# Hybrid forward pass: RWKV, sparse, memory and cross attention, and MLPs

A Trainium2 kernel in Tile, and a series of changes to it. Each change is traced through the code, then its result is given.

The kernel computes a first block with an RWKV mixer, block-sparse attention and memory attention, then further mixers, cross attention and MLP layers over 512 tokens of width 1024. Weights come from HBM through `wpool` and are split into high and low `F32R` parts, so that each projection product is three matmuls accumulated in PSUM; the Vector and Scalar engines evacuate it, and with GpSimd they normalise and gate. Most working data lies in 2 KiB-per-partition pages whose tags are bound by name in `role`, and each `space` opens a pool, so that these pools share SBUF over time. Python generators fix the order in which the stages are written. Tile derives the semaphores from reads and writes, and a page waits for a slot of its tag.

## The inputs

The reference program's inputs, by name, type and shape:

~~~text
x: float32 [1, 512, 1024]
mem: float32 [1, 256, 1024]
norm_in_g: float32 [1, 1024]
w_in: float32 [1, 1024, 3596]
rwkv_mu: float32 [1, 2176]
rwkv_w0: float32 [1, 512]
rwkv_w_up: float32 [1, 64, 512]
rwkv_a0: float32 [1, 512]
rwkv_a_up: float32 [1, 64, 512]
rwkv_k_k: float32 [1, 512]
rwkv_k_a: float32 [1, 512]
rwkv_r_k: float32 [1, 8, 64]
rwkv_ln_w: float32 [1, 512]
rwkv_ln_b: float32 [1, 512]
nsa_cmp_pos: float32 [1, 32, 64]
nsa_cmp_k_w1: float32 [1, 2048, 64]
nsa_cmp_k_w2: float32 [1, 64, 64]
nsa_cmp_v_w1: float32 [1, 2048, 64]
nsa_cmp_v_w2: float32 [1, 64, 64]
nsa_gate_b: float32 [1, 12]
nsa_out_g: float32 [1, 256]
mem_norm_g: float32 [1, 1024]
w_mem_kv: float32 [1, 1024, 512]
mem_out_g: float32 [1, 256]
w_out: float32 [1, 1024, 1024]
norm_final_g: float32 [1024]
mem_2: float32 [1, 256, 1024]
ev_norm_2: float32 [1, 1024]
ev_w_in_2: float32 [1, 1024, 1984]
diff_lq1_2: float32 [1, 64]
diff_lk1_2: float32 [1, 64]
diff_lq2_2: float32 [1, 64]
diff_lk2_2: float32 [1, 64]
diff_subln_2: float32 [1, 128]
mla_g_cq_2: float32 [1, 256]
mla_w_uq_2: float32 [1, 256, 768]
mla_g_ckv_2: float32 [1, 128]
mla_w_ukv_2: float32 [1, 128, 1024]
ev_w_out_2: float32 [1, 1024, 1024]
od_norm_2: float32 [1, 1024]
sb_w_in_2: float32 [1, 1024, 3072]
sb_w_out_2: float32 [1, 1024, 1024]
xa_norm_2: float32 [2, 1024]
xa_mem_norm_2: float32 [2, 1024]
xa_wq_2: float32 [2, 1024, 1024]
xa_wkv_2: float32 [2, 1024, 2048]
xa_wo_2: float32 [2, 1024, 1024]
mlp_norm_2: float32 [2, 1024]
mlp_w1_2: float32 [2, 1024, 4096]
mlp_w2_2: float32 [2, 4096, 1024]
final_norm_2: float32 [1024]
~~~

## The kernel

This version passes the check below. Parts that the changes do not touch are left out, as marked.

~~~python
import math
from collections import namedtuple
from contextlib import ExitStack, contextmanager
import numpy as np
import concourse.bass as bass
import concourse.tile as tile
from concourse import mybir
F32 = mybir.dt.float32
F32R = mybir.dt.float32r
BF16 = mybir.dt.bfloat16
AF = mybir.ActivationFunctionType
ALU = mybir.AluOpType
AX = mybir.AxisListType
P = 128
T = 512
D = 1024
NT = 4
KD = 8
CH = 64
NCH = T // CH
MASKED = -float(2.0 ** 100)
EPS = 1e-6
AHEAD = 2
CUT = 12
EARLY, EARLY0 = 30, 30
EARLY_KV = (0,)
NSA0 = 5
FF = 4096
_INS = ["x", "mem", "norm_in_g", "w_in", "rwkv_mu", "rwkv_w0", "rwkv_w_up", "rwkv_a0", "rwkv_a_up",
        "rwkv_k_k", "rwkv_k_a", "rwkv_r_k", "rwkv_ln_w", "rwkv_ln_b", "nsa_cmp_pos", "nsa_cmp_k_w1",
        "nsa_cmp_k_w2", "nsa_cmp_v_w1", "nsa_cmp_v_w2", "nsa_gate_b", "nsa_out_g", "mem_norm_g",
        "w_mem_kv", "mem_out_g", "w_out", "norm_final_g", "mem_2", "ev_norm_2", "ev_w_in_2",
        "diff_lq1_2", "diff_lk1_2", "diff_lq2_2", "diff_lk2_2", "diff_subln_2", "mla_g_cq_2",
        "mla_w_uq_2", "mla_g_ckv_2", "mla_w_ukv_2", "ev_w_out_2", "od_norm_2", "sb_w_in_2",
        "sb_w_out_2", "xa_norm_2", "xa_mem_norm_2", "xa_wq_2", "xa_wkv_2", "xa_wo_2", "mlp_norm_2",
        "mlp_w1_2", "mlp_w2_2", "final_norm_2"]
_VECS = [("rwkv_mu", 17), ("rwkv_w0", 4), ("rwkv_a0", 4), ("rwkv_k_k", 4), ("rwkv_k_a", 4),
         ("rwkv_r_k", 4), ("rwkv_ln_w", 4), ("rwkv_ln_b", 4), ("nsa_out_g", 2), ("mem_out_g", 2),
         ("norm_in_g", 8), ("mem_norm_g", 8), ("norm_final_g", 8), ("ev_norm_2", 8), ("od_norm_2", 8),
         ("diff_subln_2", 1), ("mla_g_cq_2", 2), ("mla_g_ckv_2", 1),
         ("xa_norm_2", 16), ("xa_mem_norm_2", 16), ("mlp_norm_2", 16), ("final_norm_2", 8)]
def _tables():
# ... lines 43 to 56 left out
    out["dist"] = np.where((np.arange(T)[None, :] - 3 * P) // CH <= p // CH, -np.abs(p - u) * 8.0,
                           MASKED).astype(np.float32)
    blk = 16 * np.arange(32)[None, None, :] + 31
    tt = (np.arange(NT)[None, :, None] * P + np.arange(P)[:, None, None])
    ok = (blk <= tt) & (np.arange(32)[None, None, :] < 31)
    out["cmpmask"] = ok.reshape(P, NT * 32).astype(np.float32)
    def rope(theta, h):
        inv = (np.float32(theta) ** (-np.arange(h, dtype=np.float32) / np.float32(h))).astype(np.float32)
        ang = (np.arange(T, dtype=np.float32)[:, None] * inv[None, :]).astype(np.float32).astype(np.float64)
        a = np.concatenate([np.cos(ang), np.sin(ang)], 1).astype(np.float32)
        return a.reshape(NT, P, 2 * h).transpose(1, 0, 2).reshape(P, NT * 2 * h)
    out["ropen"] = rope(500000.0, 8)
    out["ropem"] = rope(10000.0, 32)
    return out
def tile_kernel(ctx, tc, a, cst, cols, out, dbg=None):
    nc = tc.nc
    PSUM = bass.MemoryType.PSUM
    V, S, G, PE = nc.vector, nc.scalar, nc.gpsimd, nc.tensor
    NF, NX = (dbg or {}).get("npg", (17, 24))
    def tap(name, ap):
        if dbg is not None and name in dbg:
            nc.gpsimd.dma_start(out=dbg[name], in_=ap)
    const = ctx.enter_context(tc.tile_pool(name="const", bufs=1))
    small = ctx.enter_context(tc.tile_pool(name="small", bufs=4))
    wpool = ctx.enter_context(tc.tile_pool(name="wpool", bufs=2))
    pages = ctx.enter_context(tc.tile_pool(name="pages", bufs=1))
    ps_acc = ctx.enter_context(tc.tile_pool(name="ps_acc", bufs=1, space=PSUM))
    far = ctx.enter_context(tc.tile_pool(name="far", bufs=1, space=bass.MemoryType.DRAM))
    banks = ctx.enter_context(tc.tile_pool(name="banks", bufs=2, space=PSUM))
    def ps_a():
        return ps_acc.tile([P, 512], F32, name="acc", tag="acca")
    def ps_b():
        return ps_acc.tile([P, 512], F32, name="acc", tag="accb")
# ... lines 90 to 93 left out
    def ps_r():
        return banks.tile([P, 512], F32, name="psr", tag="psr")
    def ps_c():
        return banks.tile([P, 512], F32, name="psc", tag="psc")
    def ps_f():
        return banks.tile([P, 512], F32, name="psf", tag="psf")
# ... lines 100 to 103 left out
    def ps_x():
        return of(ps_r, ps_c, ps_f)
    def ps_any():
        return of(ps_r, ps_c, ps_f, acc_ps)
    def paged(pool, tag, n):
        return lambda name, dt=F32: pool.tile([P, T], dt, name=name, tag=tag, bufs=n)
    px = paged(pages, "px", 8)
    def pair(name, dt=F32):
        t_ = pages.tile([P, 2, T], dt, name=name, tag="py", bufs=10)
        return t_[:, 0], t_[:, 1]
    role = {}
    def page(kind):
        def new(name, dt=F32):
            return role[kind](name, dt)
        new.__name__ = kind
        return new
    pf, ph, pe, pe1, pet, pot, pss, psq, prb, pcs, pvs, pft, pft1, pyb, pwk, pwt, pyn, pcl, pnk, pmp, pmo, pxh, pxo = map(
        page, ("pf", "h", "e", "e1", "et", "o", "ss", "sq", "rb", "c", "vs", "ft", "ft1", "yb", "wk", "wt", "yn", "cl", "nk", "mp", "mo", "xh", "xo"))
    def pgr(name, new):
        return (new(name + "h", F32R), new(name + "l", F32R))
    def ypair(name):
        return pair(name, F32R)
    @contextmanager
    def space(name, side, *kinds, wides=0, mem=0):
        with tc.tile_pool(name=name, bufs=1, side=side, reuse_waits="tile") as pool:
            for *ks, n in kinds:
                for k in ks:
                    role[k] = paged(pool, ks[0], n)
            if wides:
                role["wide"] = lambda name: pool.tile([P, 1024], F32, name=name, tag="wide", bufs=wides)
            if mem:
                role["mem"] = lambda name: pool.tile([P, 256], F32, name=name, bufs=1)
            yield
    def second_pages():
        role.clear()
        ctx.enter_context(space("second", "left", ("pf", NX), ("h", 16), ("e", "e1", 6), ("et", 4), ("o", 4),
                                ("ss", 4), ("sq", 2), ("rb", 2), ("c", 2)))
    def wide(name):
        return role["wide"](name)
    H = (slice(0, 64), slice(64, 128))
    K = {}
    def load_const(n, new=pf):
        off, w = cols[n]
        K[n] = new("k_" + n)[:, :w] if w > P else small.tile([P, w], F32, name="k_" + n, bufs=1)
# ... lines 148 to 150 left out
    vec = const.tile([P, nvec], F32, name="vec")
    nc.scalar.dma_start(out=vec, in_=a["vecs"])
    off, w = cols["ident"]
    ident = const.tile([P, P], F32, name="ident")
# ... lines 155 to 159 left out
    def vcol(name, j=0):
        return vec[:, VO[name] + j:VO[name] + j + 1]
    ones = const.tile([P, 1], F32, name="ones")
    V.memset(ones, 1.0)
    lam = const.tile([P, 1], F32, name="lam")
    lam_init = 0.8 - 0.6 * math.exp(0.0)
    identb = const.tile([P, P], BF16, name="identb")
    maskb = {n: const.tile([P, P], BF16, name="mb_" + n) for n in ("causal", "strict", "chunk")}
    memrb = const.tile([P, 256], F32, name="memrb")
    mhalf = const.tile([P, 64], F32, name="mhalf")
    V.memset(mhalf, -0.5)
    def run(g):
        for _ in g:
            pass
    def stow(src, name):
        dst = far.tile([P, T], F32, name="far_" + name)
        nc.sync.dma_start(out=dst, in_=src)
        return dst
# ... lines 178 to 189 left out
    def wsplit(shape, loads):
        raw = wpool.tile(shape, F32, name="wraw", tag="wraw", bufs=2)
        for sel, src in loads:
            nc.sync.dma_start(out=sel(raw), in_=src)
        hi = wpool.tile(shape, F32R, name="whi", tag="whi", bufs=2)
        lo = wpool.tile(shape, F32R, name="wlo", tag="wlo", bufs=2)
        split(raw, hi, lo)
        return hi, lo
    def wunit(W, k0, nk, c0, w):
        rows = lambda k, n, c, w_: W[k * P:(k + n) * P, c:c + w_].rearrange("(k p) c -> p k c", p=P)
        if isinstance(c0, tuple):
# ... lines 201 to 203 left out
        return wsplit([P, nk, w], [(lambda r: r, rows(k0, nk, c0, w))])
    def proj_T(W, c0, w, X, evac, N=T, k0=0, bank=acc_ps, pre=()):
        nk = len(X)
        if isinstance(c0, tuple):
# ... lines 208 to 211 left out
        for c, cw in parts:
# ... lines 213 to 227 left out
            m0 += nm
    def proj_N(W, c0, w, X, evac, ntok=NT, k0=0, bank=acc_ps):
        nk = len(X)
        for c in range(0, w, 256):
            cw = min(256, w - c)
            units = [wunit(W, k0 + u, 4, c0 + c, cw) for u in range(0, nk, 4)]
            for t in range(ntok):
                acc = bank()
                ts_ = slice(t * P, (t + 1) * P)
                for kk in range(nk):
                    hi, lo = units[kk // 4]
                    xh, xl = X[kk]
                    for i, (l_, r_) in enumerate(((xh, hi), (xh, lo), (xl, hi))):
                        PE.matmul(acc[:, :cw], l_[:, ts_], r_[:, kk % 4, :], start=(kk == 0 and i == 0),
                                  stop=(kk == nk - 1 and i == 2))
                evac(t, c, cw, acc[:, :cw])
                yield
    def proj_wide(W, c0, w, X, evac):
        nk = len(X)
        accs = [bank() for bank in (acc_ps, ps_f) for _ in range(2)]
        for u in range(0, nk, 2):
            hi, lo = wunit(W, u, 2, c0, w)
            for t in range(NT):
                ts_ = slice(t * P, (t + 1) * P)
                for k in range(2):
                    xh, xl = X[u + k]
                    for i, (l_, r_) in enumerate(((xh, hi), (xh, lo), (xl, hi))):
                        PE.matmul(accs[t][:, :w], l_[:, ts_], r_[:, k], start=(u + k == 0 and i == 0),
                                  stop=(u + k == nk - 1 and i == 2))
                if u + 2 == nk:
                    evac(t, 0, w, accs[t][:, :w])
                yield
# ... lines 260 to 263 left out
    class Norm:
        def __init__(self, gname=None, g0=0, engines=(G,)):
# ... lines 266 to 268 left out
            self.h = []
        def square(self, ss, j, x_, engines=None, scale=1.0):
            engines = engines or self.engines
            n = len(engines)
# ... lines 273 to 282 left out
        def part(self, j):
            self.h.append(pgr("h", ph))
            split(xT[j], self.h[j][0], self.h[j][1], self.gain[:, j:j + 1])
        def totals(self, ss):
            pt = ps_r()
            for t in range(NT):
# ... lines 289 to 291 left out
        def natural(self):
            rn = small.tile([P, NT], F32, name="rn", tag="rn", bufs=2)
# ... lines 294 to 305 left out
    class Twice(Norm):
        def __init__(self, first, gname):
            super().__init__(gname, 0, (V,))
            self.first, self.us = first, []
            self.gain = small.tile([P, KD], F32, name="gain2", bufs=1)
# ... lines 311 to 315 left out
        def finish(self):
            r1 = self.natural()
            r2 = small.tile([P, NT], F32, name="rn2", bufs=1)
# ... lines 319 to 331 left out
        def part(self, j):
            V.tensor_scalar(xT[j], xT[j], vcol("final_norm_2", j), None, op0=ALU.mult)
# ... lines 334 to 338 left out
    def out_proj(W, X, nm):
        def evac(j, ps):
            V.tensor_tensor(out=xT[j], in0=xT[j], in1=ps, op=ALU.add)
            nm.add(j)
        yield from proj_T(W, 0, D, X, evac, bank=ps_any)
    def softmax_map(ps, E, sm, scale=1.0):
        nm = small.tile([P, 1], F32, name="nm", tag="nm")
        V.tensor_reduce(nm, ps, axis=AX.X, op=ALU.max, negate=True)
        if not isinstance(scale, float) or scale != 1.0:
            V.tensor_scalar(nm, nm, scale, None, op0=ALU.mult)
        S.activation(E, ps, AF.Exp, bias=nm, scale=scale, accum_out=sm)
    def column(name):
        return small.tile([P, 1], F32, name=name, tag=name, bufs=6)
    def times_v(ps, E, n, v, w, eng=None):
        for j in range(n):
            PE.transpose(ps[:, j * P:(j + 1) * P], E[:, j * P:(j + 1) * P], ident)
        ET = pet("ET")
        (eng or S.copy)(ET[:, :n * P], ps[:, :n * P])
        for k in range(n):
            PE.matmul(ps[:, :w], ET[:, k * P:(k + 1) * P], v(k), start=(k == 0), stop=(k == n - 1))
        return ps[:, :w]
    def heads_rs(sq_of, n, dv, eps, new=psq):
        ss = small.tile([P, n], F32, name="nh_ss", tag="nh_ss" + new.__name__)
        sq = new("nh_sq")
        sq3 = sq[:, :n * dv].rearrange("p (a c) -> p a c", c=dv)
        if n == 1:
            S.activation(sq3, sq_of, AF.Square, accum_out=ss)
        else:
            S.activation(sq3, sq_of, AF.Square)
            V.tensor_reduce(ss, sq3, axis=AX.X, op=ALU.add)
        rs = small.tile([P, n], F32, name="nh_rs", tag="nh_rs" + new.__name__)
        rsqrt(rs, ss, 1.0 / dv, eps)
        return rs
    def to_feature(srcs, dst, scale=None, bank=ps_x):
# ... lines 373 to 399 left out
    def hold(job):
        held.append(job)
    def release():
        while held:
            held.pop(0)()
    def load_x(each=lambda j: None):
        for j in range(KD):
            t_ = px("xT")
            nc.sync.dma_start(out=t_, in_=a["x"][j * P:(j + 1) * P])
            xT.append(t_)
            each(j)
    def mem_norm(name, gname, g0, res, bank=acc_ps, new=pf):
        known = "rn" in res
        ss = None if known else (pf if new is pf else pxo)("mss")
        hm = res["h"] = []
        for q in range(KD // 2):
            t_ = (pf if new is pf else pxo)("mT")
            nc.sync.dma_start(out=t_.rearrange("p (k c) -> p k c", k=2),
                              in_=a[name][q * 256:(q + 1) * 256].rearrange("(k p) c -> p k c", p=P))
            hp = pgr("mh", new)
            for j in (2 * q, 2 * q + 1):
                cs = slice(256 * (j % 2), 256 * (j % 2) + 256)
                split(t_[:, cs], hp[0][:, cs], hp[1][:, cs], vcol(gname, g0 + j))
                hm.append((hp[0][:, cs], hp[1][:, cs]))
            if known:
                pass
            elif q == 0:
                S.activation(ss, t_, AF.Square)
            else:
                S.activation(t_, t_, AF.Square)
                G.tensor_tensor(out=ss, in0=ss, in1=t_, op=ALU.add)
            yield
        if known:
            return
        pt = bank()
        for t in range(2):
            for i in range(2):
                PE.matmul(pt[:, t:t + 1], ss[:, 256 * i + t * P:256 * i + (t + 1) * P], ones, start=(i == 0),
                          stop=(i == 1))
        rn = res["rn"] = small.tile([P, 2], F32, name="mrn_" + name, bufs=1)
        rsqrt(rn, pt[:, :2], 1.0 / D, EPS)
        pb = bank()
        for t in range(2):
            PE.transpose(pb[:, t * P:(t + 1) * P], rn[:, t:t + 1].to_broadcast([P, P]), ident)
        rb = res["rb"] = pf("mrb") if name == "mem" else memrb
        S.copy(rb[:, :256], pb[:, :256])
        yield
    def late_constants():
        V.tensor_copy(identb, ident)
        for n in ("causal", "strict", "chunk"):
            off, w = cols[n]
            m = pe("mask")[:, :P]
            nc.sync.dma_start(out=m, in_=cst[:, off:off + w])
            V.tensor_copy(maskb[n], m)
        e = []
        for i in (1, 2):
            lql = pe("lam")
            lq, lk = lql[:, :64], lql[:, 64:128]
            for t_, n in ((lq, f"diff_lq{i}_2"), (lk, f"diff_lk{i}_2")):
                src = a[n]
                nc.sync.dma_start(out=t_, in_=bass.AP(tensor=src.tensor, offset=src.offset, ap=[[0, P], [1, 64]]))
            d_ = small.tile([P, 1], F32, name=f"ld{i}", bufs=1)
            V.scalar_tensor_tensor(out=lq, in0=lq, scalar=1.0, in1=lk, op0=ALU.mult, op1=ALU.mult, accum_out=d_)
            e_ = small.tile([P, 1], F32, name=f"le{i}", bufs=1)
            S.activation(e_, d_, AF.Exp)
            e.append(e_)
        V.tensor_tensor(out=lam, in0=e[0], in1=e[1], op=ALU.subtract)
        V.tensor_scalar(lam, lam, lam_init, None, op0=ALU.add)
    def first_block():
        Y = [None] * KD
        mp, np_, late = {}, {}, []
        with space("first", "left", ("pf", "e", "o", NF - 1), ("vs", 4)), space("yb", "right", ("yb", 4)):
            with space("proj", "right", ("h", 16), ("rb", 1)):
                with space("pu", "left", ("u", 2), wides=1):
                    with space("feat", "left", ("ft", "ss", "sq", 6), ("ft1", 6), ("c", 3)):
# ... lines 475 to 480 left out
                        load_x(start)
                        h = nm.h
                        def norms():
                            for j in range(KD):
                                nm.square(nm.ss, j, xT[j])
                            nrm.extend(nm.finish())
                        lora = pcs("lora")
                        run(shifted(h, nrm, W, 2048, 128, [lora], [16], norms, pre, ps_f))
                        xT.clear()
                        S.activation(lora[0:64], lora[0:64], AF.Tanh)
                        R = rwkv(h, nrm, W, lora, Y)
                        run(R.pairs())
                    with space("inv", "left", ("lx", 2), wides=3):
                        run(memory_kv(mp))
                        run(R.inverse())
                blk = space("blk", "left", ("wk", 4), ("wt", 2), ("yn", 2), ("cl", 4), ("mp", 4))
                blk.__enter__()
                run(R.gates())
                late_constants()
                run(R.chunks())
                run(nsa_proj(h, nrm, W, np_))
                run(memory_q(h, nrm, W, mp))
            with space("att", "right", ("nk", 4), ("e", 4), ("et", 4), ("mo", 4), ("xh", 8), ("xo", 2)):
                ng = nsa(np_, late)
                for _ in range(NSA0):
                    next(ng)
                run(memory(mp, late))
                run(ng)
                for i in EARLY_KV:
                    run(cross_kv(i, kvs[i], True))
                run(late_features(late, Y))
            blk.__exit__(None, None, None)
            load_x()
        second_pages()
        nm = Twice("norm_final_g", "ev_norm_2")
        run(out_proj(a["w_out"][0], Y, nm))
        return nm
    def by_row(dst, rb):
        def evac(m, ps):
            V.tensor_tensor(out=dst[m], in0=ps, in1=rb[:, :ps.shape[1]], op=ALU.mult)
        return evac
    def by_token(dst, rn, eng="a"):
        def evac(t, c, w, ps):
            if eng == "a":
                S.activation(dst(t, c, w), ps, AF.Copy, scale=rn[:, t:t + 1])
            else:
                V.tensor_scalar(dst(t, c, w), ps, rn[:, t:t + 1], None, op0=ALU.mult)
        return evac
    def shifted(h, nrm, W, c0, w, dst, mus, before=None, pre=(), bank=acc_ps):
        def evac(m, ps):
            if before:
                before()
            raw = px("raw")
            V.tensor_tensor(out=raw, in0=ps, in1=nrm[1], op=ALU.mult)
            df = px("df")
            G.tensor_tensor(out=df[:, 1:], in0=raw[:, :T - 1], in1=raw[:, 1:], op=ALU.subtract)
            S.mul(df[:, 0:1], raw[:, 0:1], -1.0)
            V.scalar_tensor_tensor(out=dst[m], in0=df, scalar=vcol("rwkv_mu", mus[m]), in1=raw, op0=ALU.mult,
                                   op1=ALU.add)
        yield from proj_T(W, c0, w, h, evac, bank=bank, pre=pre)
    Rwkv = namedtuple("Rwkv", "pairs inverse gates chunks")
    def rwkv(h, nrm, W, lora, Y):
        NB = 4
# ... lines 544 to 547 left out
        hv = small.tile([P, 4, 4], F32, name="hv", bufs=1)
# ... lines 549 to 557 left out
        rk2 = small.tile([P, 4, 2], F32, name="rk2", bufs=1)
# ... lines 559 to 572 left out
        def pairs():
# ... lines 574 to 579 left out
            def features(j):
# ... lines 581 to 595 left out
                pcj = small.tile([P, NCH], F32, name=f"pc{j}", bufs=1)
# ... lines 597 to 612 left out
                rn = small.tile([P, 8], F32, name="krn", tag="krn")
# ... lines 614 to 619 left out
                kb, ar = (pages.tile([P, NCH, 2, CH], F32, name=n, tag="py", bufs=10) for n in ("kb", "ar"))
# ... lines 621 to 644 left out
                bon = small.tile([P, 8], F32, name=f"bon{j}", bufs=1)
# ... lines 646 to 653 left out
        def gates():
            gt.extend(px("gT") for _ in range(4))
            yield from shifted(h, nrm, W, 1536, 512, gt, [12, 13, 14, 15])
            for j in range(4):
                gate_silu2(gt[j], px)
                gt[j] = stow(gt[j], "gt")
# ... lines 660 to 663 left out
        def inverse():
            Ld = wide("Ld").rearrange("p (i j) -> p i j", j=32)
            V.transpose(out=Ld, in_=Ud)
            Xf = wide("Xd")
            Xd = Xf.rearrange("p (c i) -> p c i", i=32)
            G.memset(Xf, 0.0)
            G.memset(Xf[:, ::33], 1.0)
            yield
            tmp = wide("Xt").rearrange("p (c i) -> p c i", i=32)
            for i in range(31):
                for eng, c0, c1 in ((V, 0, min(i + 1, CUT)), (G, CUT, i + 1)):
                    if c0 < c1:
                        n = (slice(None), slice(c0, c1), slice(i + 1, 32))
                        sh = [P, c1 - c0, 31 - i]
                        eng.tensor_tensor(out=tmp[n], in0=Xd[:, c0:c1, i, None].to_broadcast(sh),
                                          in1=Ld[:, None, i + 1:, i].to_broadcast(sh), op=ALU.mult)
                        eng.tensor_tensor(out=Xd[n], in0=Xd[n], in1=tmp[n], op=ALU.add)
                yield
            Ys = wide("Ys").rearrange("p (i b) -> p i b", b=32)
            V.transpose(out=Ys, in_=Xd.rearrange("p c i -> p i c"))
            Xs = wide("Xs").rearrange("p (c b) -> p c b", b=32)
            V.transpose(out=Xs, in_=Xd)
            for j in range(4):
                bs = slice(8 * j, 8 * j + 8)
                yb = pyb("Yb").rearrange("p (b x i) -> p b x i", x=2, i=32)
                V.tensor_tensor(out=yb, in0=Ys[:, :, bs].rearrange("p i b -> p b i")[:, :, None].to_broadcast(
                    [P, 8, 2, 32]), in1=qm[:, None, :, None].to_broadcast([P, 8, 2, 32]), op=ALU.mult)
                u3 = U12[j // 2][:, 256 * (j % 2):256 * (j % 2) + 256].rearrange("p (b t) -> p b t", t=32)
                pl = (ps_r, ps_c)[j % 2]().rearrange("p (x b t) -> p x b t", x=2, t=32)
                Lx = page("lx")("Lx")[:, :256].rearrange("p (b t) -> p b t", t=32)
                for hh in range(2):
                    q0, q1 = slice(64 * hh, 64 * hh + 32), slice(64 * hh + 32, 64 * hh + 64)
                    for b in range(8):
                        PE.matmul(pl[q1, 0, b], u3[q0, b], Xs[q0, :, 8 * j + b], start=True, stop=True)
                    S.copy(Lx[q1], pl[q1, 0])
                for hh in range(2):
                    q0, q1 = slice(64 * hh, 64 * hh + 32), slice(64 * hh + 32, 64 * hh + 64)
                    for b in range(8):
                        PE.matmul(pl[q0, 1, b], Lx[q1, b], Ys[q1, :, 8 * j + b], start=True, stop=True)
                    S.activation(yb[q0, :, 1], pl[q0, 1], AF.Copy, scale=-1.0)
                Yb.append(yb.rearrange("p b x i -> p b (x i)"))
# ... lines 705 to 759 left out
        def scan(it):
# ... lines 761 to 764 left out
            for bi in range(NB):
# ... lines 766 to 773 left out
                if c < NCH - 1:
                    for h_, hs in enumerate(H):
                        PE.matmul(pS[hs], Kn[:, bi, hs], VS[:, bi, hs], start=True, stop=True)
                    sn = small.tile([P, CH], F32, name="St", tag=f"St{j % 2}", bufs=2)
                    if s0 is None:
                        V.tensor_scalar(sn, pS, pc[j][:, c:c + 1], None, op0=ALU.mult)
                    else:
                        sd = small.tile([P, CH], F32, name="Sd", tag=f"Sd{j % 2}", bufs=1)
# ... lines 782 to 791 left out
        def close(j):
            y3 = c3(ys[j])
            mean = small.tile([P, NCH], F32, name="gmean", tag="gmean")
# ... lines 795 to 815 left out
        def chunks():
            for it in range(AHEAD):
                yield from prep(it)
            for it in range(8):
                yield from scan(it)
                if it + AHEAD < 8:
                    yield from prep(it + AHEAD)
                if order[it][1]:
                    close(order[it][0])
                    yield
        return Rwkv(pairs, inverse, gates, chunks)
    def gate_silu2(x_, new):
        th = new("th")
        S.activation(th, x_, AF.Tanh, scale=0.5)
        V.scalar_tensor_tensor(out=x_, in0=th, scalar=1.0, in1=x_, op0=ALU.add, op1=ALU.mult)
    def gated_out(o, sg, late, y0, gname, oT):
        for q in range(2):
            pt = ps_f()
# ... lines 834 to 837 left out
            V.tensor_tensor(out=o3, in0=p3, in1=rs[:, :, None].to_broadcast([P, 8, 64]), op=ALU.mult)
            V.scalar_tensor_tensor(out=o[q], in0=o[q], scalar=0.5, in1=fetch(sg[q], pf, "sgb"), op0=ALU.mult, op1=ALU.mult)
            tap(f"{gname}_{q}", o[q])
        yield
        late.append((o, y0, gname))
    def gated_nat(o, sg, late, y0, gname):
        for q in range(2):
            o3 = o[q].rearrange("p (a c) -> p a c", c=64)
            rs = heads_rs(o3, 8, 64, EPS, pf)
            G.tensor_tensor(out=o3, in0=o3, in1=rs[:, :, None].to_broadcast([P, 8, 64]), op=ALU.mult)
            V.scalar_tensor_tensor(out=o[q], in0=o[q], scalar=0.5, in1=fetch(sg[q], pf, "sgb"), op0=ALU.mult, op1=ALU.mult)
            tap(f"{gname}_{q}", o[q])
        yield
        late.append((o, y0, gname))
# ... lines 852 to 854 left out
                Y[y0 + i] = ypair("y")
                to_feature([o[t // 2][:, (t % 2) * 256 + i * P:(t % 2) * 256 + (i + 1) * P] for t in range(NT)],
                           Y[y0 + i], vcol(gname, i), ps_f)
                yield
    def half(pages, t):
        return pages[t // 2][:, (t % 2) * 256:(t % 2) * 256 + 256]
    def nsa_proj(h, nrm, W, res):
        q = [pf("nq") for _ in range(2)]
        sg = [pf("nsg") for _ in range(2)]
        kv = [pf("nkv") for _ in range(NT)]
        yield from proj_N(W, 2176, 512, h, by_token(lambda t, c, w: half((q, sg)[c // 256], t), nrm[0]))
        yield from proj_wide(W, 2688, 396, h, by_token(lambda t, c, w: kv[t][:, :w], nrm[0]))
        for i in range(2):
            gate_silu2(sg[i], pe)
            sg[i] = stow(sg[i], "nsg")
        res.update(q=q, sg=sg, kv=kv)
    def nsa(proj, late):
        qn, sg, kv = proj["q"], proj["sg"], proj["kv"]
        gb = small.tile([P, 12], F32, name="ngb", bufs=1)
        src = a["nsa_gate_b"]
        nc.sync.dma_start(out=gb, in_=bass.AP(tensor=src.tensor, offset=src.offset, ap=[[0, P], [1, 12]]))
        gs = small.tile([P, NT, 4, 3], F32, name="ngs", bufs=1)
        gs2 = gs.rearrange("p t h b -> p t (h b)")
        for t in range(NT):
            V.tensor_tensor(out=gs2[:, t], in0=kv[t][:, 0:12], in1=gb, op=ALU.add)
        S.activation(gs2, gs2, AF.Tanh, scale=0.5)
        V.tensor_scalar(gs2, gs2, 0.5, 0.5, op0=ALU.mult, op1=ALU.add)
# ... lines 882 to 890 left out
        pos = small.tile([P, 16], F32, name="pos", bufs=1)
        S.copy(pos, pp[:, :16])
        h1 = {}
        for n, r0, w1, w2 in (("k", 0, "nsa_cmp_k_w1", "nsa_cmp_k_w2"), ("v", 64, "nsa_cmp_v_w1", "nsa_cmp_v_w2")):
# ... lines 895 to 909 left out
            hb = small.tile([64, 32], F32, name="ch" + n, bufs=1)
# ... lines 911 to 947 left out
        ci = small.tile([P, NT, 32], F32, name="cinf", bufs=1)
# ... lines 949 to 955 left out
        mx = small.tile([P, 16], F32, name="cmx", bufs=1)
# ... lines 957 to 961 left out
        sm = small.tile([P, 16], F32, name="csm", bufs=1)
# ... lines 963 to 980 left out
        tmp = small.tile([P, 4, 4, 8], F32, name="rtmp", bufs=1)
# ... lines 982 to 996 left out
        for n, c0 in (("s", 140), ("w", 268)):
            pt = ps_f()
            for t in range(NT):
                PE.transpose(pt[0:64, t * P:(t + 1) * P], kv[t][:, c0:c0 + 64], ident)
            kr[n] = pgr("nk" + n, pmp)
            for hh in range(2):
                S.copy(kr[n][0][H[hh]], pt[0:64])
                V.tensor_tensor(out=kr[n][1][H[hh]], in0=pt[0:64], in1=kr[n][0][H[0]].bitcast(F32), op=ALU.subtract)
        yield
        for br, (n, c0) in enumerate((("s", 204), ("w", 332))):
            for t in range(NT):
                n_ = (t + 1) * P
                for hd in range(4):
# ... lines 1010 to 1012 left out
                    E = pe("E")
                    sm = column("sm")
                    softmax_map(ps[:, :n_], E[:, :n_], sm)
                    rc = column("rc")
                    V.reciprocal(rc, sm)
                    V.tensor_tensor(out=rc, in0=rc, in1=gs[:, t, hd, 1 + br:2 + br], op=ALU.mult)
                    po = times_v(ps, E, t + 1, lambda k: kv[k][:, c0:c0 + 64], 64,
                                 None)
                    V.scalar_tensor_tensor(out=oat(t)[:, hd], in0=po, scalar=rc, in1=oat(t)[:, hd], op0=ALU.mult,
                                           op1=ALU.add)
                    yield
        yield from gated_nat(o, sg, late, 4, "nsa_out_g")
    def memory_kv(res):
        M = {}
        yield from mem_norm("mem", "mem_norm_g", 0, M)
        hm, mrn, mrb = M["h"], M["rn"], M["rb"]
        kh = [pf("mkh", F32R) for _ in range(2)]
        kl = [pf("mkl", F32R) for _ in range(2)]
        vn = [pf("mvn", F32R) for _ in range(2)]
        half_ = lambda t_, i: t_[:, 256 * i:256 * i + 256]
        def k_evac(m, ps):
            kf = pf("mkf")[:, :256]
            V.tensor_tensor(out=kf, in0=ps, in1=mrb[:, :256], op=ALU.mult)
            stack_k(kf, [half_(kh[m], i) for i in range(2)], [half_(kl[m], i) for i in range(2)])
        yield from proj_T(a["w_mem_kv"][0], 0, 256, hm, k_evac, N=256)
        yield from proj_N(a["w_mem_kv"][0], 256, 256, hm, lambda t, c, w, ps: stack_v(ps, vn[t], 4, mrn[:, t:t + 1]),
                          ntok=2)
        res.update(kh=[half_(kh[i // 2], i % 2) for i in range(4)], kl=[half_(kl[i // 2], i % 2) for i in range(4)], vn=vn)
    def memory_q(h, nrm, W, res):
        q = [pmp("mq", F32R) for _ in range(4)]
        gt = [pf("mgt") for _ in range(2)]
        qsc = small.tile([P, NT], F32, name="mqsc", bufs=1)
        V.tensor_scalar(qsc, nrm[0], 0.125, None, op0=ALU.mult)
        yield from proj_T(W, 3084, 256, h, lambda m, ps: stack_q(ps, q[2 * m:2 * m + 2]))
        yield from proj_N(W, 3340, 256, h, by_token(lambda t, c, w: half(gt, t), nrm[0]))
        for i in range(2):
            gate_silu2(gt[i], pe)
            gt[i] = stow(gt[i], "mgt")
        res.update(q=q, gt=gt, qsc=qsc)
    def memory(proj, late):
        kh, kl, vn, q, gt, qsc = (proj[n] for n in ("kh", "kl", "vn", "q", "gt", "qsc"))
        o, oT = pair("mo"), pair("moT")
        for hd in range(4):
            hs = H[hd % 2]
            Es = [pe("mE") for _ in range(2)]
            for t in range(NT):
                ps = ps_f()
                stacked_qk(ps, q[hd], kh[hd], kl[hd], t, 256, stop=True)
                E = half(Es, t)
                sm, rc = column("sm"), column("rc")
                softmax_map(ps[:, :256], E, sm, qsc[:, t:t + 1])
                V.reciprocal(rc, sm)
                V.tensor_scalar(E, E, rc, None, op0=ALU.mult)
                yield
            po = ps_a()
            for k in range(2):
                pt = ps_f()
                for t in range(NT):
                    PE.transpose(pt[:, t * P:(t + 1) * P], half(Es, t)[:, k * P:(k + 1) * P], ident)
                eh, el = pgr("mET", pet)
                split(pt, eh, el)
                vk = vn[k][:, hd * P:(hd + 1) * P]
                if k:
                    PE.matmul(po[0:64], vk[:, 0:64], el, start=False, stop=False)
                PE.matmul(po, vk, eh, start=k == 0, stop=k == 1)
                if not k:
                    PE.matmul(po[0:64], vk[:, 0:64], el, start=False, stop=False)
                yield
            whole_v(oT[hd // 2], po, hs, H[1 - hd % 2])
        yield from gated_out(o, gt, late, 6, "mem_out_g", oT)
# ... lines 1083 to 1092 left out
    def even_mixer(nm, nxt, kv0):
        W = a["ev_w_in_2"][0]
        rn, rb = nm.finish()
        h = nm.h
        Y = [None] * KD
# ... lines 1098 to 1105 left out
        Q, KH, KL = [], [], []
# ... lines 1107 to 1110 left out
        def diff_proj(i):
# ... lines 1112 to 1115 left out
            Q.extend(new(4))
            def evac(m, ps):
                f = pf("af")
                V.tensor_tensor(out=f, in0=ps, in1=rb, op=ALU.mult)
                q = slice(4 * i + 2 * (m % 2), 4 * i + 2 * (m % 2) + 2)
                if m < 2:
                    stack_q(f, Q[q])
                else:
                    stack_k(f, KH[q], KL[q])
# ... lines 1125 to 1162 left out
        L = {}
# ... lines 1164 to 1230 left out
        def mla_attention():
            qnT, knT, qr, kr, vn = (L[n] for n in ("qnT", "knT", "qr", "kr", "vn"))
            sc_ = 192.0 ** -0.5
            for hd in range(4):
                o = pot("lo")
                for t in range(NT):
# ... lines 1237 to 1241 left out
                    E = pe("lE")
# ... lines 1243 to 1269 left out
    def odd_mixer(nm, nxt, kv1):
        W = a["sb_w_in_2"][0]
        rn, rb = nm.finish()
        h = nm.h
        Y = [None] * KD
        qsc = small.tile([P, NT], F32, name="qsc", bufs=1)
        V.tensor_scalar(qsc, rn, -0.125, None, op0=ALU.mult)
        qsc2 = small.tile([P, NT], F32, name="qsc2", bufs=1)
# ... lines 1278 to 1298 left out
        def sb_attention(gq, R):
            qs, kh, kl, vn = (R[n] for n in "qklv")
            for pr in range(2):
                yf = prb("yf")
                for i in range(2):
                    hs = H[i]
                    po = ps_f()
                    for t0 in (0, 2):
                        B = []
# ... lines 1308 to 1327 left out
        def times_vt(po, t0, B, v):
            for k0 in range(0, t0 + 2, 2):
# ... lines 1330 to 1336 left out
                for k in (k0, k0 + 1):
# ... lines 1338 to 1343 left out
                    PE.matmul(po[:, ts_], vk, eh[:, es], start=k == 0, stop=k == t0 + 1)
                    if not k:
                        PE.matmul(po[0:64, ts_], vk[:, 0:64], el[:, es], start=False, stop=False)
                yield
        R = [{} for _ in range(4)]
        run(sb_proj(0, R[0]))
        kv = iter(()) if 1 in EARLY_KV else cross_kv(1, kv1)
        for gq in range(4):
            if gq == 3:
                for _ in range(EARLY):
                    next(kv, None)
            run(sb_attention(gq, R[gq]))
            run(sb_proj(gq + 1, R[gq + 1]) if gq < 3 else kv)
# ... lines 1357 to 1361 left out
    def cross_kv(i, res, early=False):
        if early:
            yield from mem_norm("mem_2", "xa_mem_norm_2", 8 * i, mem2, ps_b, pxh)
        else:
            yield from mem_norm("mem_2", "xa_mem_norm_2", 8 * i, mem2)
        hm, mrn, mrb = mem2["h"], mem2["rn"], mem2["rb"]
        W = a["xa_wkv_2"][i]
        for n in "kv":
            res[n] = []
        def evac(n, half_, ps):
            if not half_:
                res[n].append((pxo if early else pf)("x" + n))
            dst = res[n][-1][:, 256 * half_:256 * half_ + 256]
            if n == "k":
                V.tensor_tensor(out=dst, in0=ps, in1=mrb[:, :256], op=ALU.mult)
            else:
                S.activation(dst, ps, AF.Copy, scale=mrn[:, half_:half_ + 1])
            if early and half_:
                res[n][-1] = stow(res[n][-1], "x" + n)
        units = [(n, g, u) for n in "kv" for g in range(4) for u in range(2)]
        load = lambda n, g, u: wunit(W, 4 * u, 4, (n == "v") * D + 256 * g, 256)
        w_ = load(*units[0])
        for z, (n, g, u) in enumerate(units):
            cur = w_
            if z + 1 < len(units):
                w_ = load(*units[z + 1])
            if u == 0 and early:
                accs = ps_b()
                accs = [accs[:, :256], accs[:, 256:]]
            elif u == 0:
                accs = [acc_ps() for _ in range(2)]
            for m in range(2):
                mc = slice(m * P, (m + 1) * P)
                for k in range(4):
                    x_ = hm[4 * u + k]
                    for i, (wi, xi) in enumerate(((0, 0), (0, 1), (1, 0))):
                        l_, r_ = cur[wi][:, k], x_[xi]
                        if n == "k":
                            l_ = l_[:, mc]
                        else:
                            l_, r_ = r_[:, mc], l_
                        PE.matmul(accs[m][:, :256], l_, r_, start=(u == k == i == 0 and not (early and m)),
                                  stop=(u == 1 and k == 3 and i == 2 and (m == 1 or not early)))
                    if k == 1:
                        yield
                if u == 1 and (m or not early):
                    for m_ in range(2) if early else (m,):
                        evac(n, m_, accs[m_][:, :256])
                yield
    def cross(i, kv, nm, nxt):
        kT, vn = kv["k"], kv["v"]
        rn, rb = nm.finish()
        h = nm.h
        Y = [None] * KD
        qsc = small.tile([P, NT], F32, name="xqsc", tag="xqsc", bufs=2)
        V.tensor_scalar(qsc, rn, 0.0625, None, op0=ALU.mult)
        def xa_proj(hd, R):
            R["q"] = q = [pgr("xq", pf) for _ in range(2)]
            yield from proj_T(a["xa_wq_2"][i], 256 * hd, 256, h, lambda m, ps: split(ps, *q[m]),
                              bank=acc_ps if hd else ps_any)
        def xa_attention(hd, R):
            q, (k_, v_) = R["q"], (pgr("xs", pot) for _ in range(2))
            for src, dst in ((kT[hd], k_), (vn[hd], v_)):
                split(fetch(src, pf, "xkv") if i in EARLY_KV else src, *dst)
            three = ((0, 0), (0, 1), (1, 0))
            Es = []
            for t in range(NT):
                ps = of(ps_r, ps_c)
                for z in range(2):
                    for n, (qi, ki) in enumerate(three):
                        PE.matmul(ps[:, :256], q[z][qi][:, t * P:(t + 1) * P], k_[ki][:, 256 * z:256 * z + 256],
                                  start=z == n == 0, stop=z == 1 and n == 2)
                Es.append(pe("xE"))
                sm, r1 = column("sm"), column("r1")
                softmax_map(ps[:, :256], Es[t][:, :256], sm, qsc[:, t:t + 1])
                V.reciprocal(r1, sm)
                V.tensor_scalar(Es[t][:, :256], Es[t][:, :256], r1, None, op0=ALU.mult)
                yield
            ET = []
            for z in range(2):
                pt = of(ps_r, ps_c)
                for t in range(NT):
                    PE.transpose(pt[:, t * P:(t + 1) * P], Es[t][:, z * P:(z + 1) * P], ident)
                ET.append(pgr("xET", pet))
                split(pt, *ET[z])
            yield
            for m in range(2):
                po = ps_f()
                for z in range(2):
                    for n, (vi, ei) in enumerate(three):
                        PE.matmul(po, v_[vi][:, 256 * z + m * P:256 * z + (m + 1) * P], ET[z][ei],
                                  start=z == n == 0, stop=z == 1 and n == 2)
                Y[2 * hd + m] = ypair("y")
                split(po, *Y[2 * hd + m])
                yield
        R = [{} for _ in range(4)]
        run(xa_proj(0, R[0]))
        for hd in range(4):
            run(xa_attention(hd, R[hd]))
            if hd < 3:
                run(xa_proj(hd + 1, R[hd + 1]))
        release()
        nx = nxt()
        run(out_proj(a["xa_wo_2"][i], Y, nx))
        return nx
    def mlp(i, nm, nxt):
        rn, rb = nm.finish()
        h = nm.h
        def up(g, F):
            def evac(m, ps):
                s_ = pe("frelu")
                V.scalar_tensor_tensor(out=s_, in0=ps, scalar=0.0, in1=rb, op0=ALU.max, op1=ALU.mult)
                hi, lo = ypair("f")
                S.activation(hi, s_, AF.Square)
                G.tensor_tensor(out=s_, in0=s_, in1=s_, op=ALU.mult)
                V.tensor_tensor(out=lo, in0=s_, in1=hi.bitcast(F32), op=ALU.subtract)
                F.append((hi, lo))
            yield from proj_T(a["mlp_w1_2"][i], g * 1024, 1024, h, evac, bank=ps_any)
        def down(g, F, nx):
            def evac(j, ps):
                V.tensor_tensor(out=xT[j], in0=xT[j], in1=ps, op=ALU.add)
                if nx:
                    nx.add(j)
            yield from proj_T(a["mlp_w2_2"][i], 0, D, F, evac, k0=8 * g, bank=ps_any)
        for g in range(4):
            F = []
# ... lines 1488 to 1519 left out
def _build(nc, inputs):
# ... lines 1521 to 1532 left out
    for n, arr in host.items():
        arr = np.ascontiguousarray(arr)
        arrays[f"in_{n}_dram"] = arr
        args[n] = nc.dram_tensor(f"in_{n}_dram", arr.shape, mybir.dt.from_np(arr.dtype), kind="ExternalInput").ap()
    out = nc.dram_tensor("out_0_dram", (D, T), F32, kind="ExternalOutput").ap()
# ... lines 1538 to 1548 left out
~~~

## The check

Each version is built for the chip and then run in the instruction-level simulator with its race detector on. The run must end, and the outputs must be finite and agree with the reference within bounds. A version can fail by a data race (a PSUM bank conflict among them), a semaphore race, a deadlock, NaN or inf, wrong values, a read of memory that it has not written, or a refusal by the build. The simulator fills memory that was never written with NaN and refuses most reads of bytes that still belong to an earlier tile. Tile gives a tile its slot at its first write; tiles of one tag take their slots in the order in which the code first writes them, while other ready work may be reordered; a deadlock over slots is found when the kernel is built.

## Change 1, to the kernel above

~~~diff
--- before.py
+++ after.py
@@ -24,7 +24,6 @@
 CUT = 12
 EARLY, EARLY0 = 30, 30
 EARLY_KV = (0,)
-NSA0 = 5
 FF = 4096
 _INS = ["x", "mem", "norm_in_g", "w_in", "rwkv_mu", "rwkv_w0", "rwkv_w_up", "rwkv_a0", "rwkv_a_up",
         "rwkv_k_k", "rwkv_k_a", "rwkv_r_k", "rwkv_ln_w", "rwkv_ln_b", "nsa_cmp_pos", "nsa_cmp_k_w1",
@@ -72,7 +71,7 @@
     nc = tc.nc
     PSUM = bass.MemoryType.PSUM
     V, S, G, PE = nc.vector, nc.scalar, nc.gpsimd, nc.tensor
-    NF, NX = (dbg or {}).get("npg", (17, 24))
+    NF, NX = (dbg or {}).get("npg", (16, 24))
     def tap(name, ap):
         if dbg is not None and name in dbg:
             nc.gpsimd.dma_start(out=dbg[name], in_=ap)
@@ -490,20 +489,19 @@
                         S.activation(lora[0:64], lora[0:64], AF.Tanh)
                         R = rwkv(h, nrm, W, lora, Y)
                         run(R.pairs())
-                    with space("inv", "left", ("lx", 2), wides=3):
+                    with space("inv", "left", ("lx", 2), ("xh", 8), ("xo", 2), wides=3):
                         run(memory_kv(mp))
                         run(R.inverse())
-                blk = space("blk", "left", ("wk", 4), ("wt", 2), ("yn", 2), ("cl", 4), ("mp", 4))
+                blk = space("blk", "left", ("wk", 4), ("wt", 2), ("yn", 2), ("cl", 4), ("mp", 4), ("xh", 8), ("xo", 2))
                 blk.__enter__()
                 run(R.gates())
                 late_constants()
                 run(R.chunks())
                 run(nsa_proj(h, nrm, W, np_))
                 run(memory_q(h, nrm, W, mp))
-            with space("att", "right", ("nk", 4), ("e", 4), ("et", 4), ("mo", 4), ("xh", 8), ("xo", 2)):
+            with space("att", "right", ("nk", 4), ("e", 4), ("et", 4), ("mo", 4)):
                 ng = nsa(np_, late)
-                for _ in range(NSA0):
-                    next(ng)
+                next(ng)
                 run(memory(mp, late))
                 run(ng)
                 for i in EARLY_KV:
@@ -1024,7 +1022,7 @@
         yield from gated_nat(o, sg, late, 4, "nsa_out_g")
     def memory_kv(res):
         M = {}
-        yield from mem_norm("mem", "mem_norm_g", 0, M)
+        yield from mem_norm("mem", "mem_norm_g", 0, M, new=pxh)
         hm, mrn, mrb = M["h"], M["rn"], M["rb"]
         kh = [pf("mkh", F32R) for _ in range(2)]
         kl = [pf("mkl", F32R) for _ in range(2)]
~~~

The change moves the `xh` and `xo` pages from `att` into `inv` and `blk`, has `memory_kv` norm through them, takes one page from `pf`, and runs one `nsa` step before `memory`. Two things are to be checked: whether fifteen `pf` slots cover every page live at once through `nsa_proj` and `memory_q`, and whether the enlarged `blk` fits in SBUF beside `proj`.

`memory_kv` leaves `mkh`, `mkl` and `mvn` in `pf`, two pages each, held until `memory`. Its eight `mh` pages now take the eight `xh` slots; `mss` keeps one `xo` slot and the four `mT` pages pass through the other. `nsa_proj` adds two `nq`, two `nsg` and four `nkv`, which makes 14. `role["e"]` is still the tag `pf` there, so the `th` of `gate_silu2` is the fifteenth, and it is free after its `scalar_tensor_tensor`. The two `stow` calls release `nsg`, leaving 12; `memory_q` adds two `mgt` and one `th`, again 15. Fifteen slots cover both peaks. In `att` 12 are left, and `memory`, now written after one `nsa` step, has read its six before `gated_out` asks `pf` for `sgb`.

A page takes 2 KiB per partition. Beside `proj` (17) stand `first` with 15 + 4, `yb` with 4 and `blk` with 26: 66 pages. While `inv` is open, a `wide` counting as two pages, its 12 + 6 and the 4 of `pu` make 17 + 19 + 4 + 4 + 18 = 62. The kernel already declares 66 during `att`, as 20 + 4 + 16 + 26, next to the same `const`, `small`, `wpool` and `pages`. During `att` the new sum is 19 + 4 + 26 + 16 = 65. `blk` stays open until `blk.__exit__`, after `cross_kv` has used its `xh` and `xo`.

Verdict: it passes the check.

Result: the version passed the check.

## Change 2, to the kernel above

~~~diff
--- before.py
+++ after.py
@@ -72,7 +72,7 @@
     nc = tc.nc
     PSUM = bass.MemoryType.PSUM
     V, S, G, PE = nc.vector, nc.scalar, nc.gpsimd, nc.tensor
-    NF, NX = (dbg or {}).get("npg", (17, 24))
+    NF, NX = (dbg or {}).get("npg", (13, 24))
     def tap(name, ap):
         if dbg is not None and name in dbg:
             nc.gpsimd.dma_start(out=dbg[name], in_=ap)
@@ -490,10 +490,10 @@
                         S.activation(lora[0:64], lora[0:64], AF.Tanh)
                         R = rwkv(h, nrm, W, lora, Y)
                         run(R.pairs())
-                    with space("inv", "left", ("lx", 2), wides=3):
+                    with space("inv", "left", ("lx", 2), ("xh", 8), ("xo", 2), wides=3):
                         run(memory_kv(mp))
                         run(R.inverse())
-                blk = space("blk", "left", ("wk", 4), ("wt", 2), ("yn", 2), ("cl", 4), ("mp", 4))
+                blk = space("blk", "left", ("wk", 4), ("wt", 2), ("yn", 2), ("cl", 5), ("mp", 4), ("xh", 8), ("xo", 3))
                 blk.__enter__()
                 run(R.gates())
                 late_constants()
~~~

The change cuts the shared `pf` pages from sixteen to twelve, adds `xh` and `xo` pages to `inv` and `blk`, and gives `cl` a fifth page. Two things are to be checked: whether twelve `pf` slots cover the pages that `memory_kv`, `nsa_proj` and `memory_q` keep live together, and whether `blk` and `att`, each with `xh` and `xo`, fit in SBUF together.

`memory_kv` leaves two `mkh`, two `mkl` and two `mvn` pages for `memory`; its `mh` pages end with projection matmuls, which write PSUM and need no `pf` slot. `nsa_proj` then first writes two `nq`, two `nsg`, `kv[0]` and `kv[1]`: 6 + 6 = 12. `kv[2]` needs a thirteenth. `nsg` leaves only after `gate_silu2`, whose `th` has the same tag and comes behind `kv[2]` and `kv[3]`. `nq` and `nkv` have their readers in `nsa`, which uses all four `kv[t]`. The other six wait for `memory`, whose scores begin with `ps_f()`. `proj_wide` holds both `psf` banks with `accs[2]` and `accs[3]` until `kv[2]` and `kv[3]` are written. So `kv[2]` waits for `memory`, and `memory` for `kv[2]`.

`paged` only returns a lambda, and entering `att` rebinds `role["xh"]` and `role["xo"]` before `cross_kv` calls them. Those tags of `inv` and `blk` never get a tile, so 16 + 4 + 17 + 26 = 63 pages stand against the kernel's 66. SBUF suffices; the `pf` slots deadlock.

Verdict: it deadlocks.

Result: the version deadlocked.

~~~text
DeadlockException: Deadlock detected!
Tile nkv_2871 (needed by I-3225, InstActivation from kernel.py::525) is waiting for a slot of tag 'pf' of pool 'first' (bufs=12); all of that tag's slots are held by mkh_1118, mkh_1119, mkl_1120, mkl_1121, mvn_1122, mvn_1123, nkv_2869, nkv_2870, nq_2865, nq_2866, nsg_2867, nsg_2868.
Tile psf_3460 (needed by I-3461, InstMatmult from kernel.py::885) is waiting for a slot of tag 'psf' (without tag= or offset=, a tile's tag is its name) of pool 'banks' (bufs=2); all of that tag's slots are held by psf_3107, psf_3108.
Tile whi_4778 (needed by I-4780, InstTensorCopy from kernel.py::184) is waiting for a slot of tag 'whi' (without tag= or offset=, a tile's tag is its name) of pool 'wpool' (bufs=2); all of that tag's slots are held by whi_3323, whi_3329.
[cut]
~~~

## Change 3, to the kernel above

~~~diff
--- before.py
+++ after.py
@@ -410,7 +410,7 @@
             each(j)
     def mem_norm(name, gname, g0, res, bank=acc_ps, new=pf):
         known = "rn" in res
-        ss = None if known else (pf if new is pf else pxo)("mss")
+        ss = None if known else pf("mss")
         hm = res["h"] = []
         for q in range(KD // 2):
             t_ = (pf if new is pf else pxo)("mT")
@@ -493,14 +493,14 @@
                     with space("inv", "left", ("lx", 2), wides=3):
                         run(memory_kv(mp))
                         run(R.inverse())
-                blk = space("blk", "left", ("wk", 4), ("wt", 2), ("yn", 2), ("cl", 4), ("mp", 4))
+                blk = space("blk", "left", ("wk", 4), ("wt", 2), ("yn", 2), ("cl", 4), ("mp", 4), ("xh", 8), ("xo", 1))
                 blk.__enter__()
                 run(R.gates())
                 late_constants()
                 run(R.chunks())
                 run(nsa_proj(h, nrm, W, np_))
                 run(memory_q(h, nrm, W, mp))
-            with space("att", "right", ("nk", 4), ("e", 4), ("et", 4), ("mo", 4), ("xh", 8), ("xo", 2)):
+            with space("att", "right", ("nk", 4), ("e", 4), ("et", 4), ("mo", 4)):
                 ng = nsa(np_, late)
                 for _ in range(NSA0):
                     next(ng)
~~~

The change takes every `mss` from `pf`, moves the `xh` pages from `att` to `blk`, and replaces the two `xo` pages there with one in `blk`. Two things are to be checked: whether one `xo` slot can serve each `mT`, `xk` and `xv` page in turn, and whether `blk` with nine more pages fits in SBUF beside `proj`.

`blk.__enter__()` binds `role["xo"]` to one slot, `att` no longer rebinds it, and `blk` closes only after `cross_kv`. Each `mT` is read by two `split` calls into `mh` pages, eight pages for eight `xh` slots, and by a Square that goes into `mss` or in place and then through the `G` add. None of these asks for `xo`, so each of the four `mT` pages is released before the next. `mss` takes one of 16 `pf` slots, whose `memory` and `nsa` pages are read by work that uses no `xo`. Later `evac` writes both 256-column halves of an `xk` or `xv` page together, after `m` is 1, and `stow` is its last reader. Four, four and four pages pass through the slot one at a time.

Pages are 2 KiB per partition. Beside `proj` (17) stand `first` with 20, `yb` with 4 and `blk` with 16 + 9 = 25: 66. The kernel declares the same 66 during `att`, as 20 + 4 + 16 + 26, next to the same other pools. With `att` cut to 16 pages, that stage now sums to 65.

Verdict: it passes the check.

Result: the version passed the check.
